# A change to a kernel

A Trainium2 kernel in raw Bass. Each change is traced through the code before it is run; then its result is given, and at the end why.

## The inputs

From the reference program:

~~~python
D_MODEL = 1024
BATCH = 1
SEQ = 1024
DEPTH = 1
RET_HEADS = 4
RET_HEAD_DIM = D_MODEL // 2 // RET_HEADS
RET_WIDTH = RET_HEADS * RET_HEAD_DIM
RET_CHUNK = 128
DN_HEADS = 4
DN_HEAD_DIM = D_MODEL // 2 // DN_HEADS
DN_WIDTH = DN_HEADS * DN_HEAD_DIM
DN_CHUNK = 64
CONV_WIDTH = 4
ROPE_THETA = 10000.0
N_GROUPS = 4
EXPERTS_PER_GROUP = 8
N_EXPERTS = N_GROUPS * EXPERTS_PER_GROUP
TOP_K = 2
D_EXPERT = D_MODEL // 2
N_MOD = 6
NORM_EPS = 1e-6
IN_COLS = 4 * RET_WIDTH + 4 * DN_WIDTH + 2 * DN_HEADS
GRID_W = 64
NA_HEAD_DIM = 64
NA_WIDTH = D_MODEL // 2
NA_HEADS = NA_WIDTH // NA_HEAD_DIM
NA_KH = 8
NA_KW = 16
GLA_HEADS = 4
GLA_VAL_WIDTH = D_MODEL - NA_WIDTH
GLA_DV = GLA_VAL_WIDTH // GLA_HEADS
GLA_DK = GLA_DV // 2
GLA_KEY_WIDTH = GLA_HEADS * GLA_DK
GLA_GATE_RANK = 16
GLA_GATE_NORM = 16.0
GLA_CHUNK = 64
D_MIX = NA_WIDTH + GLA_VAL_WIDTH
D_FF = 4 * D_MODEL
D_IN = sum(IN_SPLITS)
EPS = 1e-6
_drawn_inputs = setup_inputs
def setup_inputs(seed=0):
    out = dict(first_inputs(seed))
    for name, value in second_inputs(seed + 1).items():
        if name != "x":
            out[name + "_2"] = value
    return out
def setup_inputs(seed=0):
    import zlib
    import numpy as np
    out = dict(_drawn_inputs(seed))
    spreads = {}
    factors = {'dn_norm_w': 3.976,
     'norm2_w': 2.831,
     'b_group': 3.707,
     'b_expert': 5.624,
     'final_norm_w': 4.217,
     'ln_mix_g_2': 3.141,
     'na_rpb_2': 143.125,
     'gla_gate_bias_fwd_2': 4.309,
     'gla_gate_bias_bwd_2': 4.503,
     'gla_norm_g_2': 20.675,
     'ln_ff_g_2': 10.845,
     'ln_final_g_2': 21.625}
    for name, (base, spread) in spreads.items():
        noise = np.random.default_rng([zlib.crc32(name.encode()), seed]).standard_normal(out[name].shape)
        drawn = base * np.exp(spread * noise) if base else spread * noise
        out[name] = __import__('jax').numpy.asarray(drawn.astype(out[name].dtype))
    for name, factor in factors.items():
        out[name] = (out[name] * factor).astype(out[name].dtype)
    return out
~~~

## The kernel

This version passes the check below. Parts that the changes do not touch are left out, as marked.

~~~python
import itertools
import math
from collections import namedtuple
from contextlib import ExitStack
import numpy as np
import concourse.bass as bass
from concourse import mybir
F32 = mybir.dt.float32
I32 = mybir.dt.int32
U32 = mybir.dt.uint32
ALU = mybir.AluOpType
ACT = mybir.ActivationFunctionType
AX = mybir.AxisListType
ds = bass.ds
P = 128
T = 1024
D = 1024
NT = T // P
NK = D // P
# ... lines 20 to 25 left out
DC = 64
GROUPS, PER_GROUP = 4, 8
NE = GROUPS * PER_GROUP
DE = D // 2
FULLS = 2 * T // (P // 2 + 1)
BLOCKS = FULLS + NE // 2
ROWS, W = 16, 64
KH, KW = 8, 16
NAH, NAD = 8, 64
DK, DV = 64, 128
DFF = 4 * D
# ... lines 37 to 78 left out
        m.inc = (sem, step)
# ... lines 80 to 83 left out
    def up(self):
        self.made += 1
        return Mark(self.sem, self.made * self.step, self.step)
# ... lines 87 to 90 left out
class Program:
    def __init__(self, nc, ctx, io):
        self.nc, self.ctx, self.io, self.signals, self.named = nc, ctx, io, {}, {}
# ... lines 94 to 106 left out
    def on(self, names, loads="", gathers="", way=""):
        names, loads, gathers = names.split(), loads.split(), gathers.split()
        made = [self.flag(n + way) for n in names] + [self.flag(n + way, 16) for n in loads] + [self.flag(n + way, 16, new=True) for n in gathers]
        return namedtuple("Signals", names + loads + gathers)(*made)
# ... lines 111 to 118 left out
    def at(self, name, offset, *shape, dt=F32):
        self.named[name] = self.named.get(name, 0) + 1
        return self.nc.alloc_sbuf_tensor_at(f"{name}_{self.named[name]}", list(shape), dt, offset=MAP_BASE + offset)
# ... lines 122 to 168 left out
def inverse_root(k, ss, added, done):
    g, m = k.nc.gpsimd, added.up()
    g.tensor_scalar(ss, ss, EPS, None, ALU.add).then_inc(*m.inc)
    g.wait_ge(*m)
    g.tensor_tensor(ss, ss, k.c("minus_half")[:, 0:ss.shape[1]], ALU.pow).then_inc(*done.up().inc)
Front = namedtuple("Front", "x xn scrap ss acc ring cT pos posf ang cnt red cos sin w qkvg mod gate1")
RING = 3
def front_at(kb):
    return N_AT + int(kb * KB)
# ... lines 178 to 191 stand in the diff
    front_vector(k, s, b, hT, affine, affine_rows, cols, gate2)
    front_scalar(k, s, b, hT, affine)
    front_tensor(k, s, b, hT)
# ... lines 195 to 205 stand in the diff
def front_sync(k, s, b):
# ... lines 207 to 222 stand in the diff
    front_w_load(k, s, b, 1)
    for at, parts in ((2, range(11, 14)), (3, range(14, 20))):
        for q in parts:
            front_ada_load(k, s, b, q)
        sy.wait_ge(*s.projected((at - 1) * NT))
        front_w_load(k, s, b, at)
    for q in range(20, 3 * NK):
# ... lines 230 to 242 stand in the diff
        v.wait_ge(*s.ada_step(q))
    part = b.acc[:, j * 2 * D:(j + 1) * 2 * D]
# ... lines 245 to 251 stand in the diff
    for q in range(NK):
        front_ada_vector(k, s, b, q)
    v.wait_ge(*s.columns_made(1))
    v.tensor_copy(b.mod[:, 0:2 * NK], k.bank[0][:, 0:2 * NK]).then_inc(*s.columns_out.up().inc)
    v.wait_ge(*s.columns_out(1))
    v.scalar_tensor_tensor(affine[:, 0, :], b.mod[:, NK:2 * NK], 1.0, cols[:, 0, :], ALU.add, ALU.mult).then_inc(*V.up().inc)
    v.tensor_copy(affine[:, 1, :], b.mod[:, 0:NK]).then_inc(*s.affine_ready.up().inc)
    v.wait_ge(*V.now())
    v.wait_ge(*s.affine_ready(1))
# ... lines 261 to 266 stand in the diff
                v.wait_ge(*s.projected(at * NT + m + 1))
                v.tensor_copy(b.qkvg[:, m, at * BANK:(at + 1) * BANK], k.bank[m % 4][:, :]).then_inc(*s.rows_out_v.up().inc)
            if at == 0 and m + 2 < NT:
                front_turned_vector(k, s, hT, affine, m + 2)
# ... lines 271 to 276 stand in the diff
                v.wait_ge(*s.rest_out(1))
                v.scalar_tensor_tensor(affine[:, 2, :], b.mod[:, 3 * NK:4 * NK], 1.0, cols[:, 1, :], ALU.add, ALU.mult).then_inc(*V.up().inc)
                v.tensor_copy(affine[:, 3, :], b.mod[:, 2 * NK:3 * NK]).then_inc(*V.up().inc)
                v.scalar_tensor_tensor(affine_rows[:, 0, :], b.mod[:, 5 * NK:6 * NK], 1.0, cols[:, 4, :], ALU.add, ALU.mult).then_inc(*V.up().inc)
                v.tensor_copy(affine_rows[:, 1, :], b.mod[:, 4 * NK:5 * NK]).then_inc(*V.up().inc)
            if at == 3 and m == 5:
                v.wait_ge(*s.rest_made(5))
                for n, dst in enumerate((b.gate1[0][:, :], b.gate1[1][:, :], gate2[:, 0:BANK], gate2[:, BANK:])):
                    v.tensor_copy(dst, k.bank[(5, 6, 7, 4)[n]][:, :]).then_inc(*V.up().inc)
def front_ada_steps(at, m):
    if m % 2 == 0 or at == 3:
        return 0
    return 2 if at and m % 4 == 3 else 1
def front_turned_vector(k, s, hT, affine, i):
    v = k.nc.vector
    v.wait_ge(*s.turned_1(i + 1))
    for f in range(4, NK):
        src = k.bank[5 + 2 * (i % 2)][:, (f - 4) * P:(f - 3) * P]
        v.tensor_scalar(hT[:, f, i * P:(i + 1) * P], src, affine[:, 0, f:f + 1], affine[:, 1, f:f + 1], ALU.mult, ALU.add).then_inc(*s.half_1_out.up().inc)
def front_turned_scalar(k, s, hT, affine, i):
    a = k.nc.scalar
    a.wait_ge(*s.turned_0(i + 1))
# ... lines 299 to 304 stand in the diff
    if i >= 2:
        a.wait_ge(*s.turned_1(i - 1))
    a.activation(b.xn[i % 2][:, :], b.x[:, i, :], ACT.Copy, scale=b.ss[:, i:i + 1]).then_inc(*s.xn_ready.up().inc)
def front_scalar(k, s, b, hT, affine):
# ... lines 309 to 324 stand in the diff
    for at in range(4):
        for m in range(NT):
# ... lines 327 to 336 stand in the diff
    if i >= 2:
        pe.wait_ge(*s.half_0_out(4 * (i - 1)))
        pe.wait_ge(*s.half_1_out(4 * (i - 1)))
    transposes(k, k.bank[4 + 2 * (i % 2)], b.xn[i % 2][:, 0:BANK]).then_inc(*s.turned_0.up().inc)
    transposes(k, k.bank[5 + 2 * (i % 2)], b.xn[i % 2][:, BANK:]).then_inc(*s.turned_1.up().inc)
def front_columns(k, b, bank, parts):
    for n, j in enumerate(parts):
        for f in range(NK):
            at = j * D + f * P
            t = k.nc.tensor.matmul(bank[:, n * NK + f:n * NK + f + 1], b.acc[:, at:at + P], k.c("ones")[:, 0:1], start=True, stop=True)
    return t
def front_tensor(k, s, b, hT):
# ... lines 349 to 351 left out
    pe.wait_ge(*s.ada_step(NK))
    front_columns(k, b, k.bank[0], (0, 1)).then_inc(*s.columns_made.up().inc)
    pe.wait_ge(*s.columns_out(1))
    for at in range(4):
        pe.wait_ge(*(s.w_0, s.w_1)[at % 2](at // 2 + 1))
# ... lines 357 to 370 left out
def front_rest(k, s, b, n):
    pe = k.nc.tensor
    if n == 0:
        pe.wait_ge(*s.ada_step(3 * NK))
        front_columns(k, b, k.bank[4], (3, 4))
        for j in range(2 * NK):
            at = (3 + j // NK) * D + j % NK
            t = pe.matmul(k.bank[4][:, 2 * NK + j:2 * NK + j + 1], b.acc[:, at:at + D - j % NK:NK], k.c("ones")[:, 0:1], start=True, stop=True)
# ... lines 379 to 381 left out
    for at, bank in (((2 * D, 5), (2 * D + BANK, 6), (5 * D, 7)), ((5 * D + BANK, 4),))[n]:
        pe.matmul(k.bank[bank][:, :], k.c("ones"), b.acc[:, at:at + BANK], start=True, stop=True).then_inc(*s.rest_made.up().inc)
def rotary_vector(k, s, b):
    v, V = k.nc.vector, k.V
    two_pi = 2.0 * np.pi
    parts, rest = [], two_pi
    for bits in (6, 17):
        parts.append(np.floor(rest * 2.0 ** bits) / 2.0 ** bits)
        rest -= parts[-1]
    parts.append(rest)
    magic = 1.5 * 2.0 ** 23
    ang, cnt, red = b.ang[:, :, :], b.cnt[:, :, :], b.red[:, :, :]
    v.wait_ge(*s.pos_loaded(1))
    v.tensor_copy(b.posf[:, :], b.pos[:, :]).then_inc(*V.up().inc)
    v.wait_ge(*V.now())
    v.tensor_tensor(ang, wide(b.posf[:, :], 2, DH // 2), wide(k.c("inv_freq"), 1, NT), ALU.mult).then_inc(*V.up().inc)
    for n, turn in enumerate((0.0, 0.25)):
        v.wait_ge(*V.now())
        v.tensor_scalar(cnt, ang, 1.0 / two_pi, turn, ALU.mult, ALU.add).then_inc(*V.up().inc)
        v.wait_ge(*V.now())
        v.tensor_scalar(cnt, cnt, magic, -magic, ALU.add, ALU.add).then_inc(*V.up().inc)
        if n:
            v.wait_ge(*s.sine_made(n))
        src = ang
        for part in parts:
            v.wait_ge(*V.now())
            v.scalar_tensor_tensor(red, cnt, -float(part), src, ALU.mult, ALU.add).then_inc(*V.up().inc)
            src = red
        v.wait_ge(*V.now())
        v.tensor_scalar(red, red, turn * two_pi, np.pi, ALU.add, ALU.min).then_inc(*V.up().inc)
        v.wait_ge(*V.now())
        v.tensor_scalar(red, red, -np.pi, None, ALU.max).then_inc(*s.angle_ready.up().inc)
# ... lines 414 to 418 left out
def retention_prefetch(k, front_s, s, wz):
    k.nc.sync.wait_ge(*front_s.ada_step(3 * NK))
    k.nc.sync.dma_start(wz[:, :, :], k.io["w_in"][:, 7 * BANK:8 * BANK].rearrange("(k p) c -> p k c", p=P)).then_inc(*s.wz_loaded.up().inc)
def retention(k, s, f, hT, retT, z, wz, y_rows, rpb_rows, conv_s, conv_b):
    at = lambda name, kb, n: [k.at(f"r_{name}{j}", front_at(kb) + j * n * 4, P, n) for j in range(2)]
# ... lines 424 to 434 left out
def retention_sync(k, s, zero, y_rows, rpb_rows, conv_s, conv_b):
    sy = k.nc.sync
    sy.dma_start(rpb_rows, wide(k.io["rpb"], 2, W)).then_inc(*s.rpb_spread.up().inc)
    sy.wait_ge(*s.zeroed(2))
    rows = y_rows.rearrange("(p b) (r c) -> p (b r) c", p=P, c=P)
    sy.dma_start(rows, wide(zero[:, :], 1, BLOCKS * D // P)).then_inc(*s.y_cleared.up().inc)
# ... lines 441 to 462 left out
def retention_rows(b, f, n, i):
# ... lines 464 to 466 left out
    return x[:, :, 0, :], x[:, :, 1, :], y, t4, wide(f.cos[:, i, :], 1, 2 * RH), wide(f.sin[:, i, :], 1, 2 * RH)
# ... lines 468 to 540 left out
def retention_scalar(k, s, b, f, retT, n):
    a = k.nc.scalar
    bank = k.bank[3 * n:3 * n + 3]
    for i in range(n, NT, 2):
# ... lines 545 to 552 left out
        a.activation(b.kw[n][:, :], b.o[n][:, :], ACT.Square, scale=DH ** -0.5).then_inc(*s.o_squared.up().inc)
# ... lines 554 to 598 left out
def channels_load(k, s, wbuf, w, col0, n):
    cols = w[:, col0 + n * P:col0 + (n + 1) * P].rearrange("(k p) c -> p k c", p=P)
    k.nc.sync.dma_start(wbuf[n % 2][:, :, :], cols).then_inc(*(s.w_0, s.w_1)[n % 2].up().inc)
def channels_tensor(k, s, wbuf, xT, n, evacuated):
    pe = k.nc.tensor
    pe.wait_ge(*(s.w_0, s.w_1)[n % 2](n // 2 + 1))
# ... lines 605 to 610 left out
CONV_SIGNALS = ("ab_made ab_out ab_turned ab_taken a_ready neg_rate soft_part g_ready g_sums gcum_ready tail_ready g_exp beta_ready "
                "projected front_zero raw_ready taps_made conv_ready channels_turned half_0_out half_1_out squared summed eps_added root bias_ready")
def delta_gates(k):
    return Delta(*(k.at(name, front_at(101) + n * 4 * NT * RH, P, NT, RH) for n, name in enumerate(("beta", "gl", "gcum", "etail", "gtot"))))
# ... lines 615 to 622 left out
def delta_conv_signals(k):
    return k.on(CONV_SIGNALS, "w_0 w_1 w_ab_loaded taps_loaded a_log_loaded dt_loaded dn_norm_loaded bias_got bias_stored", way="_conv")
def delta_conv_prefetch(k, s, b):
    sy, io = k.nc.sync, k.io
# ... lines 627 to 659 left out
def thin_side(h, rows):
    return slice(h * P // 2, h * P // 2 + rows)
def thin_projection(k, w, xT, rows, bank):
    for f in range(NK):
        for h in range(2):
            t = k.nc.tensor.matmul(k.bank[bank + h][thin_side(h, rows), :], w[:, f, :], xT[:, f, h * BANK:(h + 1) * BANK], start=f == 0, stop=f == NK - 1)
    return t
def delta_conv_tensor(k, s, b, hT, d):
# ... lines 668 to 675 left out
    for n in range(13):
        if n < 12:
            channels_tensor(k, s, b.wbuf, hT, n, [s.raw_ready(2 * (n - 1))] if n >= 2 else [s.ab_taken(2)] if n else [])
        if n == 0:
            pe.wait_ge(*s.g_ready(1))
            glf = d.gl[:, :, :].rearrange("p m h -> p (m h)")
            for j, table in enumerate(("until", "ones")):
                t = pe.matmul(k.bank[7][:, j * 32:j * 32 + 32], k.c(table), glf, start=True, stop=True)
            t.then_inc(*s.g_sums.up().inc)
        if n:
# ... lines 686 to 689 left out
            for h, out in enumerate((s.half_0_out, s.half_1_out)):
# ... lines 691 to 697 left out
def delta_conv_scalar(k, s, b, dtok, d, rpb_rows):
# ... lines 699 to 712 left out
    a.activation(u, u, ACT.Exp, scale=-1.0).then_inc(*A.up().inc)
# ... lines 714 to 716 left out
    for n in range(13):
        if n:
# ... lines 719 to 721 left out
            if j < 2 * RH:
                for h, out in enumerate((s.half_0_out, s.half_1_out)):
# ... lines 724 to 726 left out
                    a.activation(b.sq[h][:, :, :], dtok[:, 4 * h:4 * h + 4, j * P:(j + 1) * P], ACT.Square).then_inc(*s.squared.up().inc)
# ... lines 728 to 740 left out
def delta_conv_vector(k, s, b, dtok, d):
# ... lines 742 to 761 left out
    for n in range(13):
        if n:
# ... lines 764 to 766 left out
            if j < 2 * RH:
                for h in range(2):
                    v.wait_ge(*s.squared(2 * j + h + 1))
# ... lines 770 to 786 left out
def delta_conv_gpsimd(k, s, b, dtok, z, d):
# ... lines 788 to 792 left out
    for j in range(12):
        rows = dtok[:, :, j * P:(j + 1) * P]
        if j < 2 * RH:
# ... lines 796 to 804 left out
            g.tensor_tensor(rows, rows, wide(ss, 2, P), ALU.mult).then_inc(*k.G.up().inc)
            if j == 2:
                near_bias_gpsimd(k, s, b)
        else:
# ... lines 809 to 812 left out
            g.tensor_tensor(rows, rows, d.beta[:, :, h:h + 1].broadcast_to([P, NT, P]), ALU.mult).then_inc(*k.G.up().inc)
# ... lines 814 to 910 left out
def delta_scalar(k, s, b, deltaT, n):
# ... lines 912 to 915 left out
    for c in range(NT // STREAMS):
# ... lines 917 to 924 left out
        for j, out in enumerate((b.qT, b.kT, b.kbT)):
# ... lines 926 to 942 left out
        a.activation(sq, bank[0][:, :], ACT.Square, scale=DH ** -0.5).then_inc(*s.o_squared.up().inc)
# ... lines 944 to 1064 left out
def residual_areas(k, gate1):
    f = front_at
    return Residual([k.at(f"w_mixed{h}", f(16 * h), P, NK, BANK) for h in range(2)], [k.at(f"x_mixed{m}", f(32 + 4 * m), P, D) for m in range(NT)],
                    [k.at(f"xn_mixed{n}", f(64 + 4 * n), P, D) for n in range(2)], [k.at(f"gated{n}", f(72 + 2 * n), P, BANK) for n in range(4)],
                    k.at("ss_mixed", f(80), P, NT), gate1)
def residual_signals(k):
    return k.on("out_made rows_gated x_added squared eps_added rstd xn_ready turned_0 turned_1 half_0_out half_1_out",
                "w_got_0 w_got_1 x_got_0 x_got_1 x_got_2 x_got_3 x_stored xn_stored_0 xn_stored_1", way="_res")
def residual_prefetch(k, s, b, delta_s):
    sy = k.nc.sync
    for h, (got, tiles) in enumerate(((s.w_got_0, (0, 1, 2)), (s.w_got_1, (2, 3, 4, 5)))):
        for i in tiles:
            sy.wait_ge(*delta_s[i % STREAMS].o_made(i // STREAMS + 1))
        sy.dma_start(b.w[h][:, :, :], k.io["w_out"][:, h * BANK:(h + 1) * BANK].rearrange("(k p) c -> p k c", p=P)).then_inc(*got.up().inc)
# ... lines 1079 to 1086 left out
def residual_sync(k, s, b, x_out, xn_out):
    sy = k.nc.sync
    for n, got in enumerate((s.x_got_0, s.x_got_1, s.x_got_2, s.x_got_3)):
        for m in (2 * n, 2 * n + 1):
            sy.dma_start(b.x[m][:, :], k.io["x"][m * P:(m + 1) * P, :]).then_inc(*got.up().inc)
# ... lines 1092 to 1115 left out
    pe, at = k.nc.tensor, 4 + 2 * (m % 2)
# ... lines 1117 to 1138 left out
def residual_gpsimd(k, s, b):
    g = k.nc.gpsimd
    for m in range(NT):
        for h in range(2):
            n = 2 * m + h
            if n % 4 == 0:
                g.wait_ge(*(s.x_got_0, s.x_got_1, s.x_got_2, s.x_got_3)[m // 2](2))
# ... lines 1146 to 1148 left out
        g.wait_ge(*s.squared(m + 1))
        inverse_root(k, b.ss[:, m:m + 1], s.eps_added, s.rstd)
def residual_scalar(k, s, b, hT, affine):
    a = k.nc.scalar
    for m in range(NT + 1):
        if m < NT:
# ... lines 1155 to 1159 left out
            a.activation(xn, x, ACT.Square, scale=D ** -0.5, accum_out=ss).then_inc(*s.squared.up().inc)
            a.wait_ge(*s.squared(m + 1))
            a.wait_ge(*s.rstd(m + 1))
            a.activation(xn, x, ACT.Copy, scale=ss).then_inc(*s.xn_ready.up().inc)
        if m:
            a.wait_ge(*s.turned_0(m))
            for f in range(4):
                src = k.bank[4 + 2 * ((m - 1) % 2)][:, f * P:(f + 1) * P]
                a.activation(hT[:, f, (m - 1) * P:m * P], src, ACT.Identity, scale=affine[:, 2, f:f + 1], bias=affine[:, 3, f:f + 1]).then_inc(*s.half_0_out.up().inc)
# ... lines 1169 to 1180 left out
    sy, io = k.nc.sync, k.io
# ... lines 1182 to 1309 left out
def route_blocks_vector(k, s, b, experts):
    v, V = k.nc.vector, k.V
    rows, row = k.bank[2][:, 0:NE], k.c("row")
    v.wait_ge(*s.ranks_made(1))
    v.tensor_scalar(b.low[:, :], rows, -float(P // 2), None, ALU.add).then_inc(*V.up().inc)
# ... lines 1315 to 1322 left out
    v.scalar_tensor_tensor(b.left[:, :], full, -float(P), rows, ALU.mult, ALU.add).then_inc(*V.up().inc)
# ... lines 1324 to 1328 left out
    for n, d in enumerate((1, 2, 4, 8, 16)):
# ... lines 1330 to 1385 left out
Experts = namedtuple("Experts", "w1 w3 w2 rows idx xsT act hid hidT y")
# ... lines 1387 to 1400 left out
UNITS = experts_units()
UNIT_OF_LOAD = [u for u, (_, loads, _) in enumerate(UNITS) for _ in loads]
def experts_pass(k, scale, shift, tokens, experts, known, xn, ys, indices, begin_next):
    n_at = lambda kb: N_AT + kb * KB
    sets = [[k.at(f"e_w{j}_{n}", n_at(48 * n + 16 * j), P, NK, DE) for j in range(2)] + [k.at(f"e_w2_{n}", n_at(48 * n + 32), P, DE // P, D)] for n in range(SETS)]
    b = Experts(*([w[j] for w in sets] for j in range(3)), [k.at(f"e_rows{n}", A_AT + 4 * n * KB, P, D) for n in range(ROWS_AHEAD)],
                k.at("e_idx", n_at(158), P, BLOCKS + 1, 8, dt=U32),
                [k.at(f"e_xsT{n}", n_at(144 + 4 * n), P, NK, P) for n in range(2)], k.at("e_act", n_at(152), P, DE), k.at("e_hid", n_at(154), P, DE),
                k.at("e_hidT", n_at(156), P, DE), [k.at(f"e_y{n}", A_AT + (24 + 4 * n) * KB, P, D) for n in range(2)])
# ... lines 1410 to 1415 left out
    experts_scalar(k, s, b, experts, scale, shift, ys)
    experts_vector(k, s, b, experts, scale, shift)
# ... lines 1418 to 1426 left out
    at = FULLS + NE
# ... lines 1428 to 1436 left out
def experts_sync(k, s, b, experts, known):
    sy = k.nc.sync
# ... lines 1439 to 1441 left out
    for n in range(SETS):
        for got in experts_loaded(s):
            sy.wait_ge(*got[n].now())
def experts_load_group(k, s, b, experts, used, at):
    sy = k.nc.sync
# ... lines 1447 to 1452 left out
    with sy.Else():
        first = UNITS[at][1][0]
        for got in experts_loaded(s):
            for n in range(SETS):
                before, after = (len([x for x in loads if x % SETS == n]) for loads in (range(first), range(first, len(UNIT_OF_LOAD))))
                if before:
                    sy.wait_ge(*got[n](before))
                sy.sem_inc(got[n].sem, 16 * after)
def experts_load(k, s, b, experts, used, u):
    sy, io = k.nc.sync, k.io
    up, gate, down = experts_loaded(s)
    column, loads, pair = UNITS[u]
# ... lines 1465 to 1467 left out
    tables = [2 * column - FULLS + h if pair else column for h in range(len(loads))]
    which = [sy.value_load(experts[0:1, table:table + 1], min_val=0, max_val=NE - 1) for table in tables]
    for load, e in zip(loads, which):
# ... lines 1471 to 1475 left out
        rows = lambda w: io[w][ds(e, 1)].squeeze(0).rearrange("(p k) f -> p k f", p=P)
        sy.dma_start(b.w1[n][:, :, :], rows("w1"), cond=there, bounds_check="skip_entire_dma").then_inc(*up[n].up().inc)
        sy.dma_start(b.w3[n][:, :, :], rows("w3"), cond=there, bounds_check="skip_entire_dma").then_inc(*gate[n].up().inc)
    for load, e in zip(loads, which):
# ... lines 1480 to 1483 left out
        rows = io["w2"][ds(e, 1)].squeeze(0).rearrange("(k p) f -> p k f", p=P)
        sy.dma_start(b.w2[n][:, :, :], rows, cond=there, bounds_check="skip_entire_dma").then_inc(*down[n].up().inc)
# ... lines 1486 to 1492 left out
    for at in range(ROWS_AHEAD):
# ... lines 1494 to 1496 left out
def experts_gather(k, s, b, xn, at):
    g, n = k.nc.gpsimd, at % ROWS_AHEAD
    got, column = experts_rows_got(s)[n], UNITS[at][0] if at < BLOCKS else BLOCKS
    if at >= ROWS_AHEAD:
        g.wait_ge(*s.half_1_turned(at - ROWS_AHEAD + 1))
        g.wait_ge(*got(at // ROWS_AHEAD))
    g.indirect_dma_start(out=b.rows[n][:, :], out_offset=None, in_=xn[:, :],
                         in_offset=bass.IndirectOffsetOnAxis(ap=b.idx[:, column, 0:1], axis=0)).then_inc(*got.up().inc)
# ... lines 1505 to 1516 left out
def experts_gathers_done(k, s, issued):
    for n, got in enumerate(experts_rows_got(s)):
        k.nc.gpsimd.wait_ge(*got(len(range(n, issued, ROWS_AHEAD))))
def experts_turn(k, s, b, at, half):
    out = (s.half_0_turned, s.half_1_turned)[half]
    for q in range(4):
        f = half * 4 + q
        t = k.nc.tensor.transpose(k.bank[half][:, q * P:(q + 1) * P], b.rows[at % ROWS_AHEAD][:, f:f + D - NK + 1:NK], k.c("ident"))
# ... lines 1525 to 1528 left out
def experts_blocks(engine, used, work, skip, rest, at=0):
# ... lines 1530 to 1541 left out
def experts_matmul(pe, out, xT, weights, start, stop):
    if len(weights) == 1:
        return pe.matmul(out, xT, weights[0], start=start, stop=stop)
    for h, w in enumerate(weights):
# ... lines 1546 to 1548 left out
def experts_tensor(k, s, b, experts):
    pe = k.nc.tensor
    (up, gate, down), got = experts_loaded(s), experts_rows_got(s)
    used = used_blocks(pe, experts)
    pe.wait_ge(*got[0](1))
    for half in range(2):
        experts_turn(k, s, b, 0, half)
    def work(at):
        n, loads = at % 2, UNITS[at][1]
        sets = [load % SETS for load in loads]
        for load in loads:
# ... lines 1560 to 1562 left out
        for part in range(2):
            cols = slice(part * HALF, (part + 1) * HALF)
            for j, w in enumerate((b.w1, b.w3)):
                if part == 0 and j:
                    for load in loads:
# ... lines 1568 to 1575 left out
        for part in range(2):
# ... lines 1577 to 1580 left out
            if part == 0:
                pe.wait_ge(*got[(at + 1) % ROWS_AHEAD]((at + 1) // ROWS_AHEAD + 1))
                experts_turn(k, s, b, at + 1, 0)
                experts_turn(k, s, b, at + 1, 1)
        for load in loads:
# ... lines 1586 to 1596 left out
    def skip(at):
        pe.wait_ge(*s.half_0_out(4 * (at + 1)))
        pe.wait_ge(*s.half_1_out(4 * (at + 1)))
        pe.wait_ge(*got[(at + 1) % ROWS_AHEAD]((at + 1) // ROWS_AHEAD + 1))
# ... lines 1601 to 1614 left out
def experts_rows_out(k, s, b, n, half, scale, shift):
    for q in range(4):
        f = half * 4 + q
        dst, src = b.xsT[n][:, f, :], k.bank[half][:, q * P:(q + 1) * P]
        if half:
            k.nc.vector.tensor_scalar(dst, src, scale[:, f:f + 1], shift[:, f:f + 1], ALU.mult, ALU.add).then_inc(*s.half_1_out.up().inc)
        else:
            k.nc.scalar.activation(dst, src, ACT.Identity, scale=scale[:, f:f + 1], bias=shift[:, f:f + 1]).then_inc(*s.half_0_out.up().inc)
def experts_scalar(k, s, b, experts, scale, shift, ys):
# ... lines 1624 to 1627 left out
    experts_rows_out(k, s, b, 0, 0, scale, shift)
    def work(at):
# ... lines 1630 to 1641 left out
        experts_rows_out(k, s, b, 1 - n, 0, scale, shift)
# ... lines 1643 to 1647 left out
    def skip(at):
        a.wait_ge(*s.up_made(4 * at))
        a.wait_ge(*s.half_0_turned(at + 2))
        experts_rows_out(k, s, b, 1 - at % 2, 0, scale, shift)
# ... lines 1652 to 1667 left out
def experts_vector(k, s, b, experts, scale, shift):
# ... lines 1669 to 1672 left out
    experts_rows_out(k, s, b, 0, 1, scale, shift)
    def work(at):
# ... lines 1675 to 1683 left out
        experts_rows_out(k, s, b, 1 - n, 1, scale, shift)
# ... lines 1685 to 1688 left out
    def skip(at):
        v.wait_ge(*s.up_made(4 * at))
        v.wait_ge(*s.half_1_turned(at + 2))
        experts_rows_out(k, s, b, 1 - at % 2, 1, scale, shift)
# ... lines 1693 to 1705 left out
def mix_areas(k, cols, gates, where, gate2):
    u = lambda kb: U_AT + int(kb * KB)
    return Mix([k.at(f"x_tile{n}", u(80 + 4 * n), P, D) for n in range(4)], [[k.at(f"y{n}_{j}", u(48 + 8 * n + 4 * j), P, D) for j in range(2)] for n in range(2)],
               [k.at(f"y_idx{n}", u(131.5) + 32 * n, P, 1, dt=U32) for n in range(2 * NT)],
               [k.at(f"x_normed{n}", u(72 + 4 * n), P, D) for n in range(2)], k.at("x_squares", u(64) + 128, P, 4 * NT), k.at("final_w", u(103), P, D),
# ... lines 1711 to 1713 left out
def mix_signals(k):
    return k.on("x_summed squared_1 rstd_1 x_normed squared_2 rstd_2 xn_ready turned_0 turned_1 half_0_out half_1_out projected r_out qk_out v_out idx_ready eps_added",
                "x_got_0 x_got_1 x_got_2 x_got_3 x_stored_0 x_stored_1 x_stored_2 x_stored_3 w_got_0 w_got_1 w_got_2 norm_got", "y0_got_0 y1_got_0 y0_got_1 y1_got_1", way="_mix")
def mix_x_got(s):
    return (s.x_got_0, s.x_got_1, s.x_got_2, s.x_got_3)
# ... lines 1719 to 1724 left out
    at = CHUNKS[j]
    cols = k.io["w_in_2"][:, (3 + at) * BANK:(4 + at) * BANK].rearrange("(k p) c -> p k c", p=P)
    k.nc.sync.dma_start(b.w[at][:, :, :], cols).then_inc(*(s.w_got_0, s.w_got_1, s.w_got_2)[j].up().inc)
def mix_prefetch(k, s, b, x_dram):
    mix_x_load(k, s, b, x_dram, 0)
    k.nc.sync.dma_start(b.norm_w[:, :], spread(k.io["final_norm_w"], D)).then_inc(*s.norm_got.up().inc)
# ... lines 1731 to 1748 left out
def mix_gather(k, s, b, y_rows, i):
    g, n = k.nc.gpsimd, i % 2
    got = ((s.y0_got_0, s.y1_got_0), (s.y0_got_1, s.y1_got_1))[n]
    if i >= 2:
        g.wait_ge(*s.x_summed(i - 1))
    for j in range(2):
        g.wait_ge(*s.idx_ready(2 * i + j + 1))
        if i >= 2:
            g.wait_ge(*got[j](i // 2))
        g.indirect_dma_start(out=b.y[n][j][:, :], out_offset=None, in_=y_rows[:, :],
                             in_offset=bass.IndirectOffsetOnAxis(ap=b.idx[2 * i + j][:, 0:1], axis=0)).then_inc(*got[j].up().inc)
# ... lines 1760 to 1770 left out
def mix_vector(k, s, b):
# ... lines 1772 to 1775 left out
    for i in range(NT):
        if i + 2 < NT:
            mix_vector_rows(k, s, b, i + 2)
        for j, (done, cols) in enumerate(((s.qk_out, slice(0, BANK)), (s.v_out, slice(BANK, 2 * BANK)))):
# ... lines 1780 to 1785 left out
def mix_vector_rows(k, s, b, i):
    v, V, n = k.nc.vector, k.V, i % 2
    y0, y1, x, gt = b.y[n][0][:, :], b.y[n][1][:, :], b.x[i % 4][:, :], b.gates[:, i, :]
    got = ((s.y0_got_0, s.y1_got_0), (s.y0_got_1, s.y1_got_1))[n]
    v.wait_ge(*got[0](i // 2 + 1))
# ... lines 1791 to 1793 left out
    v.wait_ge(*got[1](i // 2 + 1))
# ... lines 1795 to 1825 left out
def mix_scalar_rows(k, s, b, x_dram, x_out, i):
# ... lines 1827 to 1834 left out
    a.activation(xn, x, ACT.Square, scale=D ** -0.5, accum_out=b.ss[:, 4 * i:4 * i + 1]).then_inc(*s.squared_1.up().inc)
# ... lines 1836 to 1838 left out
    a.activation(xn, x, ACT.Square, scale=D ** -0.5, accum_out=b.ss[:, 4 * i + 1:4 * i + 2]).then_inc(*s.squared_2.up().inc)
    a.wait_ge(*s.squared_2(i + 1))
    a.wait_ge(*s.rstd_2(i + 1))
    a.activation(xn, x, ACT.Copy, scale=b.ss[:, 4 * i + 1:4 * i + 2]).then_inc(*s.xn_ready.up().inc)
def mix_scalar_turned(k, s, b, i):
    a = k.nc.scalar
    a.wait_ge(*s.turned_0(i + 1))
    for f in range(4):
        a.activation(b.nT[:, f, i * P:(i + 1) * P], k.bank[6][:, f * P:(f + 1) * P], ACT.Identity, scale=b.cols[:, 2, f:f + 1]).then_inc(*s.half_0_out.up().inc)
# ... lines 1848 to 1863 left out
def mix_project(k, s, b, i):
# ... lines 1865 to 1867 left out
    for j, at in enumerate(CHUNKS):
# ... lines 1869 to 1882 left out
def decay_prefetch(k, s, b):
    sy, io = k.nc.sync, k.io
# ... lines 1885 to 1887 left out
    for n, way in enumerate(("fwd", "bwd")):
# ... lines 1889 to 1892 left out
def decay(k, s, b, mix_s, nT):
# ... lines 1894 to 1918 left out
    for n in range(2):
# ... lines 1920 to 1923 left out
        a.activation(t, t, ACT.Exp, scale=-1.0).then_inc(*s.la_part.up().inc)
# ... lines 1925 to 1935 left out
    at = lambda name, kb, *shape: k.at(f"g_{name}{n}", U_AT + 112 * KB + n * (10 * KB + 64) + kb * KB, P, *shape)
# ... lines 1937 to 1973 left out
def near_loads(k, mix_s, d, wv, wqk, near, bias_rows):
    sy, io = k.nc.sync, k.io
# ... lines 1976 to 1978 left out
    for at in range(4):
# ... lines 1980 to 1986 left out
    for lo, n, src in ((0, NT, near.val_even[W:P, 0:NT, :]), (W, NT - 1, near.val_even[0:W, 1:NT, :])):
        sy.dma_start(near.val_odd[lo:lo + W, 0:n, :], src).then_inc(*d.val_odd_got.up().inc)
# ... lines 1989 to 2029 left out
def gla_vector(k, s, other, b, qkvr, oacc, n):
# ... lines 2031 to 2035 left out
    for r in range(NT):
# ... lines 2037 to 2058 left out
        for j, q in enumerate(gla_halves(n)):
# ... lines 2060 to 2095 left out
def gla_scalar(k, s, b, qkvr, ng, n):
# ... lines 2097 to 2100 left out
    for r in range(NT):
# ... lines 2102 to 2106 left out
        a.activation(b.eb[:, :], bank[0][:, 0:KW2], ACT.Exp, scale=1.0 / 16.0).then_inc(*s.eb_ready.up().inc)
        a.activation(b.enb[:, :], bank[0][:, 0:KW2], ACT.Exp, scale=-1.0 / 16.0).then_inc(*s.enb_ready.up().inc)
        if r:
            a.wait_ge(*s.state_ready(2 * RH * r))
        a.activation(b.dec[:, :, :], bank[1][:, 0:4].rearrange("p (a b) -> p a b", b=2), ACT.Exp, scale=1.0 / 16.0).then_inc(*s.dec_ready.up().inc)
        yield
        a.wait_ge(*s.ek_diff(c))
        a.activation(b.ek[:, :], b.ek[:, :], ACT.Exp, scale=1.0 / 16.0).then_inc(*s.ek_ready.up().inc)
# ... lines 2115 to 2121 left out
        a.activation(qkvr[:, i, 0:BANK], bank[0][:, :], ACT.Copy, scale=ng[:, 0:1]).then_inc(*s.mix_out.up().inc)
# ... lines 2123 to 2142 left out
def gla_tensor(k, s, b, qkvr, la, n):
# ... lines 2144 to 2149 left out
    for r in range(NT):
# ... lines 2151 to 2181 left out
        for p in range(2):
            cols = slice(p * 2 * DV, (p + 1) * 2 * DV)
            for q in range(2):
                rows = slice(q * DC, (q + 1) * DC)
                out = bank[0][:, cols] if q == 0 else bank[1 + p][:, 2 * DV:]
                t = pe.matmul(out, b.ek[rows, p * P:(p + 1) * P], vt[rows, cols], start=True, stop=True)
# ... lines 2188 to 2191 left out
        for j, q in enumerate(gla_halves(n)):
            rows = slice(q * DC, (q + 1) * DC)
            if r + j:
                pe.wait_ge(*s.state_ready(RH * (2 * r + j)))
            for h in range(RH):
                p, u = h // 2, h % 2
                ch = slice(u * DK, (u + 1) * DK)
                t = pe.matmul(bank[1 + u][rows, p * DV:(p + 1) * DV], b.qkT[ch, p * P + q * DC:p * P + (q + 1) * DC], b.state[ch, p, :],
# ... lines 2200 to 2222 left out
def near_window(i):
    lo = min(max(i - KH // 2, 0), ROWS - KH)
    return lo, lo - i + KH - 1
def near_scalar(k, s, b, n):
    a, q2, sc, st = k.nc.scalar, b.q2[n], b.sc[n], b.st[n]
    yield from pause(n)
    for u, i, p in near_rows(n):
        at = slice(i * W, (i + 1) * W)
        if u >= NSETS:
            a.wait_ge(*s.scored(u - NSETS + 1))
        a.activation(q2[0:W, 0:W], b.qkT[0:W, p, at], ACT.Copy, scale=NAD ** -0.5).then_inc(*k.A.up().inc)
        a.activation(q2[W:P, W:P], b.qkT[W:P, p, at], ACT.Copy, scale=NAD ** -0.5).then_inc(*s.q_ready.up().inc)
        yield from pause(3)
        a.wait_ge(*s.neg_max(u + 1))
        a.activation(sc[:, :], sc[:, :], ACT.Exp, bias=st[:, 0:1], accum_out=st[:, 1:2]).then_inc(*s.exp_ready.up().inc)
# ... lines 2238 to 2272 left out
def near_tensor(k, s, d, b, n):
    pe, bank = k.nc.tensor, k.bank[n]
    yield from pause(n)
    for u, i, p in near_rows(n):
        lo, _ = near_window(i)
        val = b.val_odd if lo % 2 else b.val_even
# ... lines 2279 to 2282 left out
        pe.matmul(bank[:, :], b.q2[n][:, :], b.qkT[:, PAIRS + p, lo * W:(lo + KH) * W], start=True, stop=True).then_inc(*s.scored.up().inc)
# ... lines 2284 to 2289 left out
        if lo % 2:
            pe.wait_ge(*d.val_odd_got(2))
        for q in range(4):
            t = pe.matmul(bank[:, 0:P], val[:, lo // 2 + q, p * P:(p + 1) * P], b.pT[n][:, q * P:(q + 1) * P], start=q == 0, stop=q == 3)
# ... lines 2294 to 2297 left out
def out_areas(k, near, qkvr, cols):
    u = lambda kb: U_AT + kb * KB
    return Out([k.at(f"x_out{m}", u(96 + 4 * m), P, D) for m in range(NT)], [k.at(f"xn_out{n}", u(80 + 4 * n), P, D) for n in range(2)],
               k.at("ss_out", EARLY_AT + 5 * KB, P, NT), k.at("hT_2", N_AT, P, NK, T), near.qkT, qkvr, cols,
               [k.at(f"out_sum{n}", u(80 + 8 * n), P, 4, BANK) for n in range(2)])
def out_signals(k):
    return k.on("mixed_summed squared eps_added rstd xn_ready turned_0 turned_1 half_0_out half_1_out",
                "x_got_0 x_got_1 x_got_2 x_got_3 x_got_4 x_got_5 x_got_6 x_got_7", way="_out")
def out_x_got(s):
    return (s.x_got_0, s.x_got_1, s.x_got_2, s.x_got_3, s.x_got_4, s.x_got_5, s.x_got_6, s.x_got_7)
def out_sync(k, s, b, x_dram):
    for m, got in enumerate(out_x_got(s)):
        k.nc.sync.dma_start(b.x[m][:, :], x_dram[m * P:(m + 1) * P, :]).then_inc(*got.up().inc)
# ... lines 2311 to 2324 left out
    pe, at = k.nc.tensor, out_turn_banks(m)
# ... lines 2326 to 2352 left out
def out_turned_scalar(k, s, b, m):
    a = k.nc.scalar
    a.wait_ge(*s.turned_0(m + 1))
    for f in range(4):
        src = k.bank[out_turn_banks(m)][:, f * P:(f + 1) * P]
        a.activation(b.hT[:, f, m * P:(m + 1) * P], src, ACT.Identity, scale=b.cols[:, 3, f:f + 1]).then_inc(*s.half_0_out.up().inc)
def out_vector(k, s, b, mlp_s):
    v = k.nc.vector
    out_mixed_vector(k, s, b, mlp_s)
    for got in out_x_got(s):
        v.wait_ge(*got(1))
# ... lines 2364 to 2371 left out
def out_root_gpsimd(k, s, b, m):
    k.nc.gpsimd.wait_ge(*s.squared(m + 1))
    inverse_root(k, b.ss[:, m:m + 1], s.eps_added, s.rstd)
def out_row_scalar(k, s, b, mlp_s, m):
    a, x, xn, ss = k.nc.scalar, b.x[m][:, :], b.xn[m % 2][:, :], b.ss[:, m:m + 1]
# ... lines 2377 to 2379 left out
    a.activation(xn, x, ACT.Square, scale=D ** -0.5, accum_out=ss).then_inc(*s.squared.up().inc)
    a.wait_ge(*s.squared(m + 1))
    a.wait_ge(*s.rstd(m + 1))
    a.activation(xn, x, ACT.Copy, scale=ss).then_inc(*s.xn_ready.up().inc)
# ... lines 2384 to 2404 left out
def mlp_areas(k):
    u = lambda kb: U_AT + kb * KB
    block = lambda name, at: k.at(name, at, P, 4, BANK)
    return Mlp([block(f"w_ff{n}", at) for n, at in enumerate([A_AT + 8 * n * KB for n in range(4)] + [u(64), u(72)])], k.at("uT", u(0), P, NK, T),
               [block(f"h_sum{n}", u(32 + 8 * n)) for n in range(3)], [block(f"u_sum{n}", u(kb)) for n, kb in enumerate((80, 56))],
               k.at("last_sq", u(88), P, D), k.at("last_ss", EARLY_AT + 4 * KB, P, NT), k.at("last_w", EARLY_AT, P, D))
def mlp_signals(k):
    return k.on("product_made copied relu_ready added u_ready w_summed h_summed u_summed x_added squared eps_added rstd row_ready",
# ... lines 2413 to 2430 left out
def mlp_load(k, s, b, ph, role):
    sy, q = k.nc.sync, (ph - 1) // 2
# ... lines 2433 to 2440 left out
    elif ph % 2 == 0:
        src = k.io["w_ff2"][q * D + kh * BANK:q * D + (kh + 1) * BANK, nh * BANK:(nh + 1) * BANK]
    else:
        src = k.io["w_ff1"][kh * BANK:(kh + 1) * BANK, q * D + nh * BANK:q * D + (nh + 1) * BANK]
    got = (s.w_got_0, s.w_got_1, s.w_got_2, s.w_got_3)[role]
    sy.dma_start(mlp_blocks(b, ph)[role][:, :, :], src.rearrange("(k p) c -> p k c", p=P)).then_inc(*got.up().inc)
# ... lines 2447 to 2449 left out
def mlp(k, s, b, out_s, out_b, out):
    k.nc.sync.dma_start(b.norm_w[:, :], spread(k.io["ln_final_g_2"], D)).then_inc(*s.norm_got.up().inc)
# ... lines 2452 to 2460 left out
    for at in range(NT // 2, NT):
# ... lines 2462 to 2520 left out
def mlp_scalar(k, s, b, x, out):
# ... lines 2522 to 2532 left out
    for at in range(NT):
        a.wait_ge(*(s.added(28 + 44 * QUARTERS - 8 + at + 1)))
        if at:
            a.wait_ge(*s.squared(at))
        a.activation(b.sq[:, :], x[at][:, :], ACT.Square, scale=D ** -0.5, accum_out=b.ss[:, at:at + 1]).then_inc(*s.squared.up().inc)
# ... lines 2538 to 2541 left out
def mlp_gpsimd(k, s, b, out_s, out_b):
# ... lines 2543 to 2566 left out
    for at in range(NT):
        g.wait_ge(*s.squared(at + 1))
# ... lines 2569 to 2597 left out
    v, (rows, cols) = k.nc.vector, DOWN_PLACES[step]
# ... lines 2599 to 2605 left out
def mlp_h_sums_vector(k, s, b, hT, m):
    v, lo, hi = k.nc.vector, slice(m * P, (m + 1) * P), slice(BANK + m * P, BANK + (m + 1) * P)
# ... lines 2608 to 2704 left out
    io = {n: a[n][0] for n in ("x", "w_ada", "w_in", "w_out", "w_group", "w_expert", "w1", "w3", "w2",
                               "w_in_2", "w_out_2", "w_ff1_2", "w_ff2_2")}
# ... lines 2707 to 2715 left out
        io[n] = vec(src)
# ... lines 2717 to 2727 left out
    io = {n: nc.dram_tensor(f"in_{n}", a.shape, mybir.dt.from_np(a.dtype), kind="ExternalInput").ap() for n, a in arrays.items()}
# ... lines 2729 to 2732 left out
~~~

## The check

Each version is built for the chip and then run in the instruction-level simulator with its race detector on. The run must end, and the outputs must be finite and agree with the reference within bounds. A version can fail by a data race, a semaphore race, a deadlock, NaN or inf, wrong values, a read of memory that it has not written, or a refusal by the build. The simulator fills memory that was never written with NaN and refuses most reads of bytes that still belong to an earlier tile.

## Change 1, to the kernel above

~~~diff
--- before.py
+++ after.py
@@ -178,14 +178,14 @@
 def front_areas(k):
     f = front_at
     return Front(k.at("x_first", f(32), P, NT, D), [k.at(f"xn_first{n}", f(84 + 4 * n), P, D) for n in range(2)], k.at("x_scrap", f(92), P, D), k.at("ss_first", f(96), P, NT),
-                 k.at("mod_acc", f(100), P, 6 * D), [k.at(f"wa{n}", f(124 + 8 * n), P, 2 * D) for n in range(RING)], k.at("cT", f(148), P, NK),
+                 k.at("mod_acc", f(100), P, 6 * D), [k.at(f"wa{n}", f(at), P, 2 * D) for n, at in enumerate((124, 132, 140, 0, 8, 16, 24, 148.5))], k.at("cT", f(148), P, NK),
                  k.at("pos", f(148) + 64, P, NT, dt=I32), k.at("posf", f(148) + 128, P, NT), *(k.at(f"rot_{n}", f(148.5 + 2 * n), P, NT, DH // 2) for n in range(3)),
                  k.at("cos", f(64), P, NT, DH // 2), k.at("sin", f(66), P, NT, DH // 2), [k.at(f"w_in{n}", f(68 + 16 * n), P, NK, BANK) for n in range(2)],
                  k.at("qkvg", f(0), P, NT, 4 * BANK), k.at("mod", f(159), P, 6 * NK), [k.at(f"gate1_{h}", f(at), P, BANK) for h, at in enumerate((122, 156))])
 def front(k, b, hT, affine, affine_rows, cols, gate2, ret_s, wz):
     s = k.on("acc_zero c_silu ada_step columns_made columns_out affine_ready squared eps_added rstd xn_ready turned_0 turned_1 half_0_out half_1_out projected "
              "rows_out_a rows_out_v angle_ready sine_made rest_made rest_out",
-             "c_loaded pos_loaded ada_bias wa_0 wa_1 wa_2 x_got_0 x_got_1 x_got_2 x_got_3 w_0 w_1")
+             "c_loaded pos_loaded ada_bias rest_bias wa_0 wa_1 wa_2 wa_3 wa_4 wa_5 wa_6 wa_7 x_got_0 x_got_1 x_got_2 x_got_3 w_0 w_1")
     front_sync(k, s, b)
     retention_prefetch(k, s, ret_s, wz)
     front_gpsimd(k, s, b)
@@ -195,11 +195,17 @@
     k.meet()
     k.retire(s)
 def front_ada_load(k, s, b, q):
-    n = q % RING
-    if q >= RING:
-        k.nc.sync.wait_ge(*s.ada_step(q - RING + 1))
+    n = q if q < NK else (q - NK) % RING
+    if q >= NK:
+        k.nc.sync.wait_ge(*s.ada_step(q - RING + 1 if q >= NK + RING else q - NK + 1))
     rows = k.io["w_ada"][q % NK * P:(q % NK + 1) * P, q // NK * 2 * D:(q // NK + 1) * 2 * D]
-    k.nc.sync.dma_start(b.ring[n][:, :], rows).then_inc(*(s.wa_0, s.wa_1, s.wa_2)[n].up().inc)
+    k.nc.sync.dma_start(b.ring[n][:, :], rows).then_inc(*(s.wa_0, s.wa_1, s.wa_2, s.wa_3, s.wa_4, s.wa_5, s.wa_6, s.wa_7)[n].up().inc)
+def front_bias_load(k, s, b, lo, hi):
+    k.nc.sync.wait_ge(*s.acc_zero(2 if lo else 1))
+    k.nc.sync.dma_start(b.acc[0:1, lo:hi], k.io["b_ada"][:, lo:hi]).then_inc(*(s.rest_bias if lo else s.ada_bias).up().inc)
+def front_x_load(k, s, b, n):
+    rows = k.io["x"][2 * n * P:2 * (n + 1) * P, :].rearrange("(m p) c -> p m c", p=P)
+    k.nc.sync.dma_start(b.x[:, 2 * n:2 * (n + 1), :], rows).then_inc(*(s.x_got_0, s.x_got_1, s.x_got_2, s.x_got_3)[n].up().inc)
 def front_w_load(k, s, b, at):
     cols = k.io["w_in"][:, at * BANK:(at + 1) * BANK].rearrange("(k p) c -> p k c", p=P)
     k.nc.sync.dma_start(b.w[at % 2][:, :, :], cols).then_inc(*(s.w_0, s.w_1)[at % 2].up().inc)
@@ -207,16 +213,16 @@
     sy, io = k.nc.sync, k.io
     sy.dma_start(b.cT[:, :], io["cT"]).then_inc(*s.c_loaded.up().inc)
     sy.dma_start(b.pos[:, :], io["positions"]).then_inc(*s.pos_loaded.up().inc)
-    for q in range(RING):
+    for q in range(NK):
         front_ada_load(k, s, b, q)
-    sy.wait_ge(*s.acc_zero(1))
-    sy.dma_start(b.acc[0:1, :], io["b_ada"]).then_inc(*s.ada_bias.up().inc)
-    for n, got in enumerate((s.x_got_0, s.x_got_1, s.x_got_2, s.x_got_3)):
-        rows = io["x"][2 * n * P:2 * (n + 1) * P, :].rearrange("(m p) c -> p m c", p=P)
-        sy.dma_start(b.x[:, 2 * n:2 * (n + 1), :], rows).then_inc(*got.up().inc)
-        front_ada_load(k, s, b, RING + n)
-    front_ada_load(k, s, b, 7)
+        if q == 0:
+            front_bias_load(k, s, b, 0, 2 * D)
+        if q == 3:
+            front_x_load(k, s, b, 0)
+    front_bias_load(k, s, b, 2 * D, 6 * D)
     front_w_load(k, s, b, 0)
+    for n in range(1, NT // 2):
+        front_x_load(k, s, b, n)
     for q in range(NK, NK + RING):
         front_ada_load(k, s, b, q)
     sy.wait_ge(*s.turned_1(NT))
@@ -230,13 +236,15 @@
         front_ada_load(k, s, b, q)
 def front_gpsimd(k, s, b):
     g = k.nc.gpsimd
-    g.memset(b.acc[:, :], 0.0).then_inc(*s.acc_zero.up().inc)
+    g.memset(b.acc[:, 0:2 * D], 0.0).then_inc(*s.acc_zero.up().inc)
+    g.memset(b.acc[:, 2 * D:], 0.0).then_inc(*s.acc_zero.up().inc)
     for i in range(NT):
         g.wait_ge(*s.squared(i + 1))
         inverse_root(k, b.ss[:, i:i + 1], s.eps_added, s.rstd)
 def front_ada_vector(k, s, b, q):
-    v, n, j = k.nc.vector, q % RING, q // NK
-    v.wait_ge(*(s.wa_0, s.wa_1, s.wa_2)[n](q // RING + 1))
+    v, j = k.nc.vector, q // NK
+    n, loads = (q, 1) if q < NK else ((q - NK) % RING, (q - NK) // RING + 2)
+    v.wait_ge(*(s.wa_0, s.wa_1, s.wa_2, s.wa_3, s.wa_4, s.wa_5, s.wa_6, s.wa_7)[n](loads))
     if q >= NK and q % NK == 0:
         v.wait_ge(*s.ada_step(q))
     if q % NK:
@@ -245,7 +253,6 @@
     v.scalar_tensor_tensor(part, b.ring[n][:, :], b.cT[:, q % NK:q % NK + 1], part, ALU.mult, ALU.add).then_inc(*s.ada_step.up().inc)
 def front_vector(k, s, b, hT, affine, affine_rows, cols, gate2):
     v, V = k.nc.vector, k.V
-    rotary_vector(k, s, b)
     v.wait_ge(*s.acc_zero(1))
     v.wait_ge(*s.ada_bias(1))
     v.wait_ge(*s.c_silu(1))
@@ -261,6 +268,8 @@
     for i in range(2):
         front_turned_vector(k, s, hT, affine, i)
     q = NK
+    v.wait_ge(*s.acc_zero(2))
+    v.wait_ge(*s.rest_bias(1))
     for at in range(4):
         for m in range(NT):
             if m % 2:
@@ -271,6 +280,8 @@
             for _ in range(front_ada_steps(at, m)):
                 front_ada_vector(k, s, b, q)
                 q += 1
+            if at == 3 and m == 1:
+                rotary_vector(k, s, b)
             if at == 3 and m == 3:
                 v.wait_ge(*s.rest_made(1))
                 v.tensor_copy(b.mod[:, 2 * NK:6 * NK], k.bank[4][:, 0:4 * NK]).then_inc(*s.rest_out.up().inc)
@@ -299,6 +310,12 @@
     for f in range(4):
         src = k.bank[4 + 2 * (i % 2)][:, f * P:(f + 1) * P]
         a.activation(hT[:, f, i * P:(i + 1) * P], src, ACT.Identity, scale=affine[:, 0, f:f + 1], bias=affine[:, 1, f:f + 1]).then_inc(*s.half_0_out.up().inc)
+def front_squares_scalar(k, s, b, i):
+    a = k.nc.scalar
+    a.wait_ge(*(s.x_got_0, s.x_got_1, s.x_got_2, s.x_got_3)[i // 2](1))
+    if i:
+        a.wait_ge(*s.squared(i))
+    a.activation(b.scrap[:, :], b.x[:, i, :], ACT.Square, scale=D ** -0.5, accum_out=b.ss[:, i:i + 1]).then_inc(*s.squared.up().inc)
 def front_rows_scalar(k, s, b, i):
     a = k.nc.scalar
     a.wait_ge(*s.rstd(i + 1))
@@ -309,16 +326,11 @@
     a = k.nc.scalar
     a.wait_ge(*s.c_loaded(1))
     a.activation(b.cT[:, :], b.cT[:, :], ACT.Silu).then_inc(*s.c_silu.up().inc)
-    for n, out in enumerate((b.sin, b.cos)):
-        a.wait_ge(*s.angle_ready(n + 1))
-        a.activation(out[:, :, :], b.red[:, :, :], ACT.Sin).then_inc(*s.sine_made.up().inc)
-    for i in range(NT):
-        a.wait_ge(*(s.x_got_0, s.x_got_1, s.x_got_2, s.x_got_3)[i // 2](1))
-        if i:
-            a.wait_ge(*s.squared(i))
-        a.activation(b.scrap[:, :], b.x[:, i, :], ACT.Square, scale=D ** -0.5, accum_out=b.ss[:, i:i + 1]).then_inc(*s.squared.up().inc)
-    for i in range(4):
-        front_rows_scalar(k, s, b, i)
+    for i in range(0, 4, 2):
+        for j in (i, i + 1):
+            front_squares_scalar(k, s, b, j)
+        for j in (i, i + 1):
+            front_rows_scalar(k, s, b, j)
     a.wait_ge(*s.affine_ready(1))
     for i in range(2):
         front_turned_scalar(k, s, hT, affine, i)
@@ -327,10 +339,15 @@
             if at == 0 and m + 2 < NT:
                 front_turned_scalar(k, s, hT, affine, m + 2)
             if at == 0 and m + 4 < NT:
+                front_squares_scalar(k, s, b, m + 4)
                 front_rows_scalar(k, s, b, m + 4)
             if m % 2 == 0:
                 a.wait_ge(*s.projected(at * NT + m + 1))
                 a.activation(b.qkvg[:, m, at * BANK:(at + 1) * BANK], k.bank[m % 4][:, :], ACT.Copy).then_inc(*s.rows_out_a.up().inc)
+            if at == 3 and m == 2:
+                for n, out in enumerate((b.sin, b.cos)):
+                    a.wait_ge(*s.angle_ready(n + 1))
+                    a.activation(out[:, :, :], b.red[:, :, :], ACT.Sin).then_inc(*s.sine_made.up().inc)
 def front_turn(k, s, b, i):
     pe = k.nc.tensor
     pe.wait_ge(*s.xn_ready(i + 1))
~~~

### Trace

1. Hunks in order.
 - front_areas: the ring grows from three 8 KiB slots to eight, at 124, 132, 140, 0, 8, 16, 24 and 148.5 KiB. Signals: adds rest_bias and wa_3 to wa_7.
 - front_ada_load: new slot index and free-slot wait. New helpers front_bias_load and front_x_load.
 - front_sync: eight first loads, bias in two parts, w_in block 0 before x parts 1 to 3.
 - front_gpsimd: the memset of acc becomes two, each raising acc_zero.
 - front_ada_vector: slot and load count recomputed.
 - front_vector: rotary_vector moves from the start to at == 3, m == 1; waits on acc_zero(2) and rest_bias(1) are added before step 8.
 - Scalar: squares become interleaved with rows; the two Sin activations move to at == 3, m == 2.

2. Map, in KiB from N_AT. x_first is 32 to 64, xn 84 to 92, scrap 92 to 96, ss at 96, acc 100 to 124. The rot tiles are 148.5 to 154.5, cos 64 to 66, sin 66 to 68, w_in 68 to 84 and 84 to 100. qkvg is 0 to 64, gate1 122 to 124 and 156 to 158, mod at 159. New slots 3 to 6 cover 0 to 32, which is qkvg rows m = 0 to 3. Slot 7 covers 148.5 to 156.5: the rot tiles plus the first half KiB of gate1_1. cT, pos and posf end at 148 KiB plus 160 bytes, below slot 7 at plus 512. The highest new byte, 156.5, stays under the existing mod tile.

3. Can a qkvg write land in slots 3 to 6 before the ring is read? The first such write waits `s.projected(at * NT + m + 1)`. The tensor engine passes `pe.wait_ge(*s.ada_step(NK))` before projecting, so all eight vector reads are complete, and each followed its DMA through a wa wait. That line orders both writers.

4. Slot 7 against the rot tiles. Step q = 7 waits wa_7(1) and raises ada_step to 8. The vector engine then waits columns_made(1), which follows ada_step(8). The writes of ang, cnt and red come far later, at at == 3. gate1_1 is written at at == 3, m == 5, later still. Ordered.

5. Ring counts. For q = 0 to 7, n = q and the load count is 1.
 q = 8: slot 0, sync waits ada_step(1), vector waits wa_0(2).
 q = 10: slot 2, ada_step(3), wa_2(2).
 q = 11: slot 0, ada_step(11 - 3 + 1 = 9), wa_0((3)//3 + 2 = 3). Step 9 is the finish of q = 8, the previous user.
 q = 23: slot 0, ada_step(21), the finish of q = 20; wa_0 count 15//3 + 2 = 7, and the loads on slot 0 are q = 0, 8, 11, 14, 17, 20, 23, seven.
 Could two DMA loads on one wa semaphore blur a count? The Trainium skill's DMA page warns of two in flight on one semaphore. Each later load waits an ada_step raised after the earlier full count was waited for, so only one is in flight.

6. acc in two parts. The first memset covers columns 0 to 2047, the second 2048 to 6143. Bias part one waits acc_zero(1) and writes row 0 of the first range; the vector engine waits acc_zero(1) and ada_bias(1). Bias part two waits acc_zero(2), and vector waits acc_zero(2) and rest_bias(1) before q = 8, whose part starts at 2048. Both acc_zero increments come from one engine in sequence, and the value 1 is produced by the first. The Trainium skill's GPSIMD page warns that consecutive Pool instructions do not order the cores; here the two memsets touch disjoint columns and all consumers use completion semaphores. The column matmuls before step 8 read only 0 to 2047: disjoint from it. `io["b_ada"][:, lo:hi]` matches a [1, 2D] or [1, 4D] destination if the source is [1, 6D], the shape its old whole-row copy implied.

7. Squares and rows. Scalar runs squares 0, 1, rows 0, 1, squares 2, 3, rows 2, 3, then squares m + 4 and rows m + 4 for m = 0 to 3. Square i waits its x_got, and squared(i) for scrap. gpsimd waits squared(i + 1) in the same order, and the row waits rstd(i + 1). Row 2 waits turned_1(1), which needs xn_ready(1), already raised. Does anything overwrite x before the late square 7? x rows 6 and 7 are at 56 to 64, under qkvg m = 7, written after projected(8), which needs hT tile 7 and hence row 7. Row m = 4 of qkvg covers x 0 and 1, finished early; m = 6 covers x 4 and 5, finished before projection 5 or 6 of those tiles. The w_in block 1 load over xn, scrap and ss waits turned_1(NT), which follows xn_ready(8) and so square 7.

8. Startup deadlock? Sync before q = 8 waits only acc_zero(1) and acc_zero(2), raised by gpsimd with no prior wait. x parts 1 to 3 follow with no scalar dependence. q = 8 to 10 wait ada_step 1 to 3, whose loads and bias were already issued. q = 11 follows turned_1(8); row 7 is produced by scalar at m = 3, while vector needs q = 11 only at at == 0, m == 7. No cycle.

9. Rotary moved. Vector reaches it after its copy for at = 3, m = 1, and in the second turn waits sine_made(1). Scalar reaches Sin after projected(27). Could the tensor engine hold projection 27 for something vector does after rotary? Vector's next acts, the m = 3 copy and rest_out, come after projected(28), so a tensor wait on them before 27 would already have deadlocked the earlier order. The m = 5 projection needs the m = 1 copy, issued before rotary. So Sin runs, releases red for the second angle, and angle_ready(2) lets the second Sin run. Inside rotary each dependent step still waits V.now(). pos is loaded at the start under pos_loaded. cos and sin are read in retention, after k.meet(); no printed front tile shares 64 to 68.

10. One neighbour needs more: retention_prefetch loads wz after ada_step(24). The last ada steps run at at == 2, m == 7, so this DMA can now overlap rotary. Does wz share 148.5 to 154.5 or 64 to 68? The allocation of wz is left out. Its wait matches reuse of the ring slots 124 to 148, but no printed line places it, so no fault follows.

11. Semaphores: six more names in this phase, retired after the meet. The full live set is left out.

12. Weighing: the ring, acc, x and rot reuses are all ordered by printed waits. The riskiest new access is slot 7 sharing bytes with the rot tiles and gate1_1, closed by `v.wait_ge(*s.columns_made(1))` behind ada_step(NK); the placement of wz remains the residual doubt. The forecast is that the version passes.

Verdict before the run: it passes the check (chance of passing: 80 in 100).

### Result

The version passed the check. It also gave the right result on a Trainium2 chip.

## Why change 1 passed

A near version failed with a semaphore race:

~~~text
SemaphoreRace: DVE (I-245) waits for semaphore $152 ada_bias_52 >= 16, which can be met by SP (I-153) (incremented it to 16) and also by SP (I-163) (incremented it to 32): on hardware the wait may pass after either.
~~~

From that version to this one:

~~~diff
--- before.py
+++ after.py
@@ -186,5 +186,5 @@
     s = k.on("acc_zero c_silu ada_step columns_made columns_out affine_ready squared eps_added rstd xn_ready turned_0 turned_1 half_0_out half_1_out projected "
              "rows_out_a rows_out_v angle_ready sine_made rest_made rest_out",
-             "c_loaded pos_loaded ada_bias wa_0 wa_1 wa_2 wa_3 wa_4 wa_5 wa_6 wa_7 x_got_0 x_got_1 x_got_2 x_got_3 w_0 w_1")
+             "c_loaded pos_loaded ada_bias rest_bias wa_0 wa_1 wa_2 wa_3 wa_4 wa_5 wa_6 wa_7 x_got_0 x_got_1 x_got_2 x_got_3 w_0 w_1")
     front_sync(k, s, b)
     retention_prefetch(k, s, ret_s, wz)
@@ -203,5 +203,5 @@
 def front_bias_load(k, s, b, lo, hi):
     k.nc.sync.wait_ge(*s.acc_zero(2 if lo else 1))
-    k.nc.sync.dma_start(b.acc[0:1, lo:hi], k.io["b_ada"][:, lo:hi]).then_inc(*s.ada_bias.up().inc)
+    k.nc.sync.dma_start(b.acc[0:1, lo:hi], k.io["b_ada"][:, lo:hi]).then_inc(*(s.rest_bias if lo else s.ada_bias).up().inc)
 def front_x_load(k, s, b, n):
     rows = k.io["x"][2 * n * P:2 * (n + 1) * P, :].rearrange("(m p) c -> p m c", p=P)
@@ -270,5 +270,5 @@
     q = NK
     v.wait_ge(*s.acc_zero(2))
-    v.wait_ge(*s.ada_bias(2))
+    v.wait_ge(*s.rest_bias(1))
     for at in range(4):
         for m in range(NT):
~~~

The easiest break was the split bias load. `front_bias_load` now runs twice on the SP queue: for columns 0 to 2047 straight after the first `w_ada` load, and for 2048 to 6143 after the eighth. The second call waits only for `acc_zero(2)`. Nothing makes SP wait until the first bias DMA has completed, so both can be in flight together.

What keeps it right is `(s.rest_bias if lo else s.ada_bias)`. Each load raises its own semaphore to 16, so `v.wait_ge(*s.ada_bias(1))` can be met only by the first and `v.wait_ge(*s.rest_bias(1))` only by the second.

In the near version both loads raised `ada_bias`. The message says that the DVE wait for `ada_bias_52 >= 16` can be met by SP I-153 or SP I-163; these are likely the two bias loads. The lines that differ are exactly the signal list, the increment and the second wait. The rule comes from the message. The Trainium skill's DMA page supports it: with two DMAs in flight on one semaphore, early engine completions of the later one can fill the count before the earlier has landed. On a chip the near version could start step 0 on row 0 of `acc` before its bias arrived (not run).

The trace in hindsight. Step 6 decided the place that mattered: it pairs `ada_bias(1)` with the first bias load and `rest_bias(1)` with the second. It did not ask what two bias loads on one semaphore would do. Step 5 put that question, but only for the `wa` semaphores, where each later load waits for an `ada_step` raised after the earlier full count. The passing forecast is thus sound, with the near version's risk closed only in passing.

Step 9 rested partly on the left-out tensor lines, step 10 on the unprinted place of `wz`, step 11 on the unprinted semaphore set, and step 6 on the inferred shape of `b_ada`. The passing check settles these for the simulator, and the chip run gave the right result.

To carry over. When one DMA is split into two on the same queue and the first part is waited for on its own, check that each part's wait has its own semaphore, or that the second part is issued only after the first part's full count has been waited for.
